# A change to a kernel

A Trainium2 kernel in raw Bass. Each change is traced through the code before it is run; then its result is given, and at the end why.

## The inputs

From the reference program:

~~~python
D_MODEL = 1024
BATCH = 1
SEQ = 256
DEPTH = 1
HEAD_DIM = 64
MIX_WIDTH = D_MODEL
RWKV_WIDTH = MIX_WIDTH // 2
MOBA_WIDTH = MIX_WIDTH - RWKV_WIDTH
RWKV_HEADS = RWKV_WIDTH // HEAD_DIM
MOBA_HEADS = MOBA_WIDTH // HEAD_DIM
DECAY_LORA = max(32, int(round(1.8 * D_MODEL ** 0.5 / 32)) * 32)
AAA_LORA = max(32, int(round(1.8 * D_MODEL ** 0.5 / 32)) * 32)
GATE_LORA = max(32, int(round(0.6 * D_MODEL ** 0.8 / 32)) * 32)
RWKV_LN_EPS = 64e-5
RWKV_PROJ = 3 * RWKV_WIDTH + DECAY_LORA + AAA_LORA + GATE_LORA
MOBA_PROJ = 3 * MOBA_WIDTH
IN_COLS = RWKV_PROJ + MOBA_PROJ
MOBA_BLOCK = 256
MOBA_TOPK = 3
MOBA_QUERY_CHUNK = 16
N_EXPERTS = 32
TOP_K = 4
D_FF = D_MODEL
SWIGLU_LIMIT = 7.0
SWIGLU_ALPHA = 1.702
EXPERT_ROWS = 128
NORM_EPS = 1e-6
N_MIXERS = 2
N_MEM = 256
MEM_HEADS = 4
MEM_HD = 64
SB_HEADS = 12
SB_HD = 64
SB_BLOCK = 128
HG_HEADS = 6
HG_DK = 128
HG_DV = 128
HG_CHUNK = 64
D_FF_2 = 4 * D_MODEL
D_MIX = SB_HEADS * SB_HD + MEM_HEADS * MEM_HD
LN_EPS = 1e-5
def setup_inputs(seed=0):
    out = dict(first_inputs(seed))
    for name, value in second_inputs(seed + 1).items():
        if name != "x":
            out[name + "_2"] = value
    return out
def setup_inputs(seed=0):
    import zlib
    import numpy as np
    out = dict(_drawn_inputs(seed))
    spreads = {}
    factors = {'norm1_g': 3.438,
     'rwkv_w_up': 8.0,
     'rwkv_k_k': 25.269,
     'rwkv_k_a': 3.539,
     'rwkv_ln_g': 18.589,
     'rwkv_ln_b': 45.591,
     'q_norm_g': 8.0,
     'k_norm_g': 8.0,
     'b_router': 30.878,
     'b_gate_up': 62.231,
     'b_down': 64.0,
     'ln_ffn_b_2': 2.782,
     'norm2_g': 4.894}
    for name, (base, spread) in spreads.items():
        noise = np.random.default_rng([zlib.crc32(name.encode()), seed]).standard_normal(out[name].shape)
        drawn = base * np.exp(spread * noise) if base else spread * noise
        out[name] = __import__('jax').numpy.asarray(drawn.astype(out[name].dtype))
    for name, factor in factors.items():
        out[name] = (out[name] * factor).astype(out[name].dtype)
    return out
~~~

## The kernel

This version passes the check below. Parts that the changes do not touch are left out, as marked.

~~~python
from contextlib import ExitStack
import math
import numpy as np
import concourse.bass as bass
from concourse import mybir
F32 = mybir.dt.float32
I32 = mybir.dt.int32
ALU = mybir.AluOpType
ACT = mybir.ActivationFunctionType
AX = mybir.AxisListType
P = 128
D = 1024
T = 256
KT = D // P
TT = T // P
# ... lines 16 to 21 left out
FF = 1024
# ... lines 23 to 29 left out
RING = 9
PRO_RING = 4
FILL = [4, 5, 6, 7, 0, 1, 8, 2, 3]
POST_SLOTS = [7, 0, 1, 8]
SLOT = 4096
UNROLL = 3
CHUNKS_E = 6
N_MOE = E_N * CHUNKS_E
TOP_K = 4
N_ITEM = E_N + (T * TOP_K - 1) // CAP + 1
N_PRO = 22
LEVELS = [1, 2, 4, 8, 16, 32, 64]
ROW = {}
_r = 0
for _name, _n in [("b_ada", 48), ("c", 8), ("norm1_g", 8), ("norm2_g", 8), ("mu", 15), ("w0", 4), ("a0", 4),
                  ("k_k", 4), ("k_a", 4), ("r_k", 4), ("ln_g", 4), ("ln_b", 4), ("qn", 1), ("kn", 1)]:
    ROW[_name] = _r
    _r += _n
N_ROWS = _r
ROW2 = {"lnm_g": N_ROWS, "lnm_b": N_ROWS + 8, "lnf_g": N_ROWS + 16, "lnf_b": N_ROWS + 24}
N_ROWS2 = 32
N_FIRST = ROW["norm2_g"]
MILESTONES = {
    "tensor": [
        "par_turned", "xss", "mod_turned", "par2_turned", "lora_w", "lora_a", "lora_g", "kkss", "bonss", "qkss", "vturned",
        "biki_turned", "shift_0", "shift_1", "wsh_spread", "logits", "ranks",
    ],
# ... lines 57 to 68 stand in the diff
    def __init__(self, eng, sem):
        self.eng, self.sem, self.n = eng, sem, 0
    def add(self, ins):
        self.n += 1
        ins.then_inc(self.sem, 1)
    def wait(self):
        self.eng.wait_ge(self.sem, self.n)
    def link(self, ins):
        self.add(ins)
        self.wait()
def build(nc, a, out):
    ctx = ExitStack()
    with ctx:
        def sb(name, shape, dt=F32):
            return ctx.enter_context(nc.sbuf_tensor(name, shape, dt))
        sems = {}
        def S(name):
            if name not in sems:
                sems[name] = ctx.enter_context(nc.semaphore(name))
            return sems[name]
        passed = {e: 0 for e in MILESTONES}
        def mark(name):
            e = next(e for e in MILESTONES if name in MILESTONES[e])
            assert MILESTONES[e][passed[e]] == name, (e, name)
            passed[e] += 1
            return S(f"{e}_milestones"), 1
        def at(name):
            e = next(e for e in MILESTONES if name in MILESTONES[e])
            return S(f"{e}_milestones"), MILESTONES[e].index(name) + 1
        ring = sb("ring", [P, RING, SLOT])
# ... lines 99 to 127 left out
        ln_st = sb("ln_st", [P, TT, 2, 6])
        ln_mv = sb("ln_mv", [P, TT, 2])
# ... lines 130 to 148 left out
        hT = ring[:, 8, 0:KT * T].rearrange("p (k t) -> p k t", k=KT)
        tok = sb("tok", [P, TT, D])
        yT = sb("yT", [P, KT, T])
        work = sb("work", [P, 6560])
        psum = ctx.enter_context(nc.psum_tensor("psum", [P, 8, 512], F32))
        def B(i):
            return psum[:, i, :]
        ws = ring[:, 4:8, :].rearrange("p a b -> p (a b)")
        def view(base, off, shape):
            n = int(np.prod(shape))
            v = base[:, off:off + n]
            if len(shape) == 1:
                return v
            names = "abcd"[:len(shape)]
            kw = {names[i]: shape[i] for i in range(len(shape))}
            return v.rearrange(f"p ({' '.join(names)}) -> p {' '.join(names)}", **kw)
        hT_f = hT[:, :, :].rearrange("p a b -> p (a b)")
        tok_f = tok[:, :, :].rearrange("p a b -> p (a b)")
        work_f = work[:, :]
# ... lines 168 to 182 left out
        praw = [view(work_f, 0, [4, T + 1]), view(work_f, 1028, [4, T + 1])]
        qk = view(work_f, 2056, [8, T])
        vm = view(work_f, 4104, [TT, RW])
        s0 = view(work_f, 5128, [RT, HD])
        bonus = view(work_f, 5384, [RT, T])
# ... lines 188 to 190 left out
        sc_p = [view(work_f, 0, [2, 3 * P]), view(ring[:, 8, :], 0, [2, 3 * P])]
        pt_p = view(work_f, 768, [2, 3 * P])
        ktr = [view(ws, 0, [8, 2 * P]), view(ws, 12032, [8, 2 * P])]
        atr = [view(ws, 2048, [8, P]), view(ws, 14080, [8, P])]
        y_inv = [view(ws, 3072, [8, HD]), view(work_f, 4096, [8, HD])]
        rr, uu = view(ws, 9984, [8, HD]), view(ws, 10496, [8, HD])
        diag = [view(work_f, 1024 * c, [8, HD]) for c in range(2)]
        off = [view(work_f, 1024 * c + 512, [8, HD]) for c in range(2)]
        bt = [view(work_f, 2048 + 512 * c, [8, HD]) for c in range(2)]
        x_inv = [view(work_f, 3072, [8, HD]), view(ws, 15104, [8, HD])]
        xt_inv = [view(work_f, 3584, [8, HD]), view(ws, 15616, [8, HD])]
        w2 = view(work_f, 4608, [8, HD])
# ... lines 203 to 207 left out
        wl = view(work_f, 2056, [3, RW])
        b_down = view(work_f, 0, [D])[0:E_N, :]
# ... lines 210 to 213 left out
        ada_last = [view(work_f, o, [512]) for o in (3072, 4736)]
        mod_acc = ([ring[:, 8, KT * T + 512 * i:KT * T + 512 * (i + 1)] for i in range(4)]
                   + [sb("mod_acc4", [P, 512])[:, :]])
        x2sq = view(work_f, 1024, [KT, T])
        shift_d = view(work_f, 5384, [KT, P])
        act = view(work_f, 2048, [4, 2, CAP])
        act_tm = view(work_f, 2560, [512])
        xe = view(work_f, 3072, [4, 2, CAP])
        ended = yT[0:1, 2:8, :].rearrange("p a b -> p (a b)").rearrange("p (g e) -> p g e", g=N_ITEM)
        x_tm = yT[:, 0:2, :].rearrange("p a b -> p (a b)")
        ye = view(work_f, 3584, [512])
        sel = view(work_f, 4096, [TT, CAP])
        selw = view(work_f, 4224, [TT, 2, CAP])
        selT = view(work_f, 4480, [T])
        gt = view(work_f, 4736, [512])
        ut = view(work_f, 5248, [512])
        sgm = view(work_f, 5760, [512])
        one_e = view(work_f, 6272, [CAP])
        bgu = sb("bgu", [P, 512])[:, :]
        mem_tok = view(ws, 9984, [TT, D])
        memT = view(tok_f, 0, [KT, T])
        ws2 = ring[:, 3:7, :].rearrange("p a b -> p (a b)")
        sbq = view(ws2, 0, [6, T])
        sbk = view(ws2, 1536, [6, T])
        sbv = view(ws2, 3072, [TT, SB_W])
        qm = view(ws2, 4608, [2, T])
        ms = view(ws2, 5120, [4, T])
        mpt = view(ws2, 6144, [4, T])
        ee = [view(ws2, 7168 + 1024 * i, [2, 512]) for i in range(2)]
        sp = [view(ws2, 9216 + 1024 * i, [2, 512]) for i in range(2)]
        ln_rows = [view(ws2, 11264 + 1024 * j, [D]) for j in range(4)]
# ... lines 245 to 250 stand in the diff
        def by_four(v):
            return v.rearrange("p (c q) -> p q c", c=4)
        def chunk_cols(w, c0, n):
            return w[:, c0:c0 + n].rearrange("(k p) n -> p k n", p=P)
        W_IN = [(1536, LORA), (512, 512), (0, 512), (1024, 512), (1824, 512), (2336, 512), (2848, 512)]
        MOBA_SMALL = [16, 52]
        PRO = ([("ada", i) for i in range(4)] + [("in", 0), ("in", 1)]
               + [v for i in range(5) for v in (("ada", 4 + i), ("in", 2 + i))]
               + [("mem", 0), ("ada", 9), ("out", 0), ("out", 1), ("ada", 10), ("ada", 11)])
        assert len(PRO) == N_PRO
        def pos(kind, i):
            return PRO.index((kind, i))
        def on_dve(n):
            return PRO[n][0] == "ada" and 4 <= PRO[n][1] < 9
        def halves_before(n):
            return 2 * sum(not on_dve(x) for x in range(n))
        def ada_rows(s):
            return ring[:, s, :].rearrange("p (k n) -> p k n", k=2)
        def pro_slot(n):
            return (n + 2) % PRO_RING
        def slot8(s, n=512):
            return ring[:, s, 0:KT * n].rearrange("p (k n) -> p k n", k=KT)
        def moe_slot(m):
            return FILL[m % RING]
        W_SB = [[(2304, T), (0, T)], [(768, 512)], [(256, 512)], [(1280, 512)], [(1792, 512)]]
        N_POST = len(W_SB) + 2 + 8 + 8
        def moe_loads(s):
            return sum(moe_slot(m) == s for m in range(N_MOE))
        def post_slot(n):
            return POST_SLOTS[n % 4]
        def post_count(n):
            return sum(len(W_SB[x]) if x < len(W_SB) else 1 for x in range(n % 4, n + 1, 4))
        block = ctx.enter_context(nc.Block())
        @block.sync
        def _(sp_):
# ... lines 286 to 292 left out
            load(tok[:, :, :], a["x"][0].rearrange("(i p) d -> p i d", p=P), S("x_in"))
            for n in range(N_PRO):
# ... lines 295 to 305 left out
                elif kind == "in":
                    c0, w = W_IN[i]
                    load(slot8(s, w), chunk_cols(a["w_in"][0], c0, w), S(f"pro_in{s}"))
# ... lines 309 to 322 left out
            def moe_src(e, j):
                if j < 4:
                    h, c0 = j // 2, 2 * (j % 2)
                    return a["w_gate_up"][0, e, 512 * h:512 * (h + 1), :].rearrange(
                        "(p c) n -> p c n", c=4)[:, c0:c0 + 2, :]
                return a["w_down"][0, e, 512 * (j - 4):512 * (j - 3), :].rearrange("(p c) n -> p c n", c=4)
            def moe_src_dyn(e, j):
                if j < 4:
                    h, c0 = j // 2, 2 * (j % 2)
                    return a["w_gate_up"][0, bass.ds(e, 1), 512 * h:512 * (h + 1), :].rearrange(
                        "o (p c) n -> p (o c) n", c=4)[:, c0:c0 + 2, :]
                return a["w_down"][0, bass.ds(e, 1), 512 * (j - 4):512 * (j - 3), :].rearrange(
                    "o (p c) n -> p (o c) n", c=4)
            def moe_dst(m):
                s, j = moe_slot(m), m % CHUNKS_E
                return ring[:, s, :].rearrange("p (k n) -> p k n", k=2 if j < 4 else 4)
            for m in range(RING):
# ... lines 340 to 346 left out
                load(moe_dst(m), moe_src(m // CHUNKS_E, m % CHUNKS_E), S(f"moe_in{moe_slot(m)}"))
# ... lines 348 to 357 left out
            with sp_.Fori(0, full) as i:
                for c in range(step):
# ... lines 360 to 363 left out
                    load(moe_dst(m), moe_src_dyn(i * UNROLL + m // CHUNKS_E, m % CHUNKS_E),
                         S(f"moe_in{moe_slot(m)}"))
            for c in range(full * step, N_MOE - RING):
# ... lines 367 to 370 left out
                load(moe_dst(m), moe_src(m // CHUNKS_E, m % CHUNKS_E), S(f"moe_in{moe_slot(m)}"))
            g_early = last_of(E_N - 2)
            g = last_of(E_N - 1)
            for n in range(N_POST):
                s = post_slot(n)
# ... lines 376 to 385 left out
                else:
                    sp_.wait_ge(S("down_used"), 2 * (n - 18))
                if n < 5:
                    c = 0
                    for c0, w in W_SB[n]:
                        load(slot8(s)[:, :, c:c + w], chunk_cols(a["w_in_sb_2"][0], c0, w), S(f"moe_in{s}"))
                        c += w
                elif n < 7:
                    load(slot8(s), chunk_cols(a["w_out_2"][0], 512 * (n - 5), 512), S(f"moe_in{s}"))
                elif n < 15:
                    load(slot8(s), chunk_cols(a["w_up_2"][0], 512 * (n - 7), 512), S(f"moe_in{s}"))
                else:
                    r0 = 512 * (n - 15)
                    load(ring[:, s, :].rearrange("p (k n) -> p k n", k=4),
                         a["w_down_2"][0, r0:r0 + 512, :].rearrange("(k p) n -> p k n", p=P), S(f"moe_in{s}"))
            for i in range(TT):
                for h in range(2):
                    sp_.wait_ge(S("out_ready"), 2 * i + h + 1)
                    nc.sync.dma_start(out[0, i * P:(i + 1) * P, 512 * h:512 * (h + 1)],
                                      tok[:, i, 512 * h:512 * (h + 1)]).then_inc(S("out_stored"), 16)
            sp_.wait_ge(S("out_stored"), 16 * 4)
        @block.gpsimd
        def _(g):
# ... lines 409 to 430 left out
            ch.wait()
# ... lines 432 to 456 left out
            ch.wait()
# ... lines 458 to 464 left out
            ch.wait()
# ... lines 466 to 489 left out
        def _(pe):
# ... lines 491 to 497 left out
            for b in range(4):
                for k in (2 * b, 2 * b + 1):
                    for i in range(TT):
                        last = tr(bank2(4 + b)[:, k % 2, i * P:(i + 1) * P], tok[:, i, k * P:(k + 1) * P])
# ... lines 502 to 533 left out
            def mod_sum(x, bank, c0):
                pe.wait_ge(S("mod_acc"), x - 3)
                for j in range(4):
                    last = mm(B(bank)[:, c0 + j:c0 + j + 1], mod_acc[x - 4][:, j * P:(j + 1) * P], ones[:, 0:1],
                              start=True, stop=True)
                last.then_inc(S("mod_sum"), 1)
            def proj(n, job):
# ... lines 541 to 543 left out
                for half in range(2):
                    if job >= 4:
                        pe.wait_ge(S("proj_copied"), job - 3)
                    bank = 1 + job % 4
                    if job == 1:
                        pe.wait_ge(S("memT_ready"), 4)
                    for jj in range(2):
                        j = 2 * half + jj
# ... lines 552 to 554 left out
                        for k in range(KT):
                            last = mm(bank2(bank)[0:m, jj, :], w[:, k, j * P:j * P + m], hT[:, k, :],
                                      start=k == 0, stop=k == KT - 1)
                    last.then_inc(S("halves_used"), 1)
                    job += 1
                return job
            pe.wait_ge(*at("h_ready"))
            pe.wait_ge(S("h_ready_d"), 1)
            job = 0
            for n in (4, 5, 6):
                job = proj(n, job)
# ... lines 566 to 578 left out
            job = proj(7, job)
# ... lines 580 to 592 left out
            for n in (8, 9):
                if n == 8:
                    pe.wait_ge(*at("g_copied"))
                job = proj(n, job)
            def vm_rows(half, ks):
                for k in ks:
                    last = mm(B([1, 4][half]), hT[:, k, half * P:(half + 1) * P], slot8(pro_slot(pos("in", 6)))[:, k, :],
                              start=k == 0, stop=k == KT - 1)
                return last
            def qk_spread(pair, bank):
                for jj in range(2):
                    mm(bank2(bank)[:, jj, :], bc16[0:16, 4 * pair + 2 * jj:4 * pair + 2 * jj + 2, :].rearrange(
# ... lines 605 to 725 left out
            def wkv_keys(c, half):
                for q, par_, m, p0 in heads:
                    if m // 2 == half:
# ... lines 729 to 856 left out
            def w_out_part(n, half, ks):
                for jj in range(2):
                    j = 2 * half + jj
                    for k in ks:
                        last = mm(bank2(4 + 2 * (n - 18) + half)[:, jj, :], slot8(pro_slot(pos("out", n - 18)))[:, k, j * P:(j + 1) * P],
                                  yT[:, k, :], start=k == 4 and jj == 0, stop=k == 3, skip_group_check=True)
# ... lines 863 to 896 left out
            pe.wait_ge(*at("shift_out"))
# ... lines 898 to 916 left out
            def gather(g):
                pe.wait_ge(S("e_sel"), g)
                for ti in range(TT):
                    for h in range(2):
                        last = mm(B(0)[CAP * h:CAP * (h + 1), :], sel[:, ti, :],
                                  tok[:, ti, 512 * h:512 * (h + 1)], start=ti == 0, stop=ti == TT - 1)
# ... lines 923 to 952 left out
            def expert(pieces, landed, passes):
                slots = [moe_slot(m) for m in pieces]
                n = pe.value_load(passes, min_val=1, max_val=T // CAP)
                with pe.Fori(0, n):
# ... lines 957 to 966 left out
                    def gate_up(k, u):
                        w = ring[:, slots[k // 2], :].rearrange("p (k n) -> p k n", k=2)
                        for h in range(2):
                            c0 = FF * u + 512 * h
                            ins = mm(B(1 + u)[CAP * h:CAP * (h + 1), :], xe[:, k % 4, k // 4, :],
                                     w[:, k % 2, c0:c0 + 512], start=False, stop=k == KT - 1)
# ... lines 973 to 1000 left out
                    for k in range(KT):
                        if k % 4 == 0:
                            landed(4 + k // 4)
                        w = ring[:, slots[4 + k // 4], :].rearrange("p (k n) -> p k n", k=4)
# ... lines 1005 to 1011 left out
            with pe.Fori(0, rounds) as i:
                for j in range(UNROLL):
                    pieces = range(CHUNKS_E * j, CHUNKS_E * (j + 1))
                    def landed(c):
                        m = pieces[c]
                        pe.wait_ge(S(f"moe_in{moe_slot(m)}"), i * (16 * per_round) + 16 * (m // RING + 1))
                    expert(pieces, landed, npass[0:1, bass.ds(i * UNROLL + j, 1)])
            for e in range(rounds * UNROLL, E_N):
                pieces = range(CHUNKS_E * e, CHUNKS_E * (e + 1))
                def landed(c):
                    pe.wait_ge(S(f"moe_in{moe_slot(pieces[c])}"), 16 * (pieces[c] // RING + 1))
# ... lines 1023 to 1027 left out
            def arrived2(n):
                pe.wait_ge(S(f"moe_in{post_slot(n)}"), 16 * (moe_loads(post_slot(n)) + post_count(n)))
            def post_w(n):
                return slot8(post_slot(n))
# ... lines 1032 to 1037 left out
            def lin_rows(j, n, c0):
                b = job_bank(j)
                arrived2(n)
                for jj in range(2):
                    for k in range(KT):
                        if j == 0 and jj == 0:
                            pe.wait_ge(S("x3"), k + 1)
                        last = mm(bank2(b)[:, jj, :], post_w(n)[:, k, c0 + jj * P:c0 + (jj + 1) * P], xT[:, k, :],
# ... lines 1046 to 1102 left out
            for b in range(4):
                for jj in range(2):
                    for i in range(TT):
                        k = 2 * b + jj
                        last = tr(B(2 + b)[:, (i * 2 + jj) * P:(i * 2 + jj + 1) * P], xT[:, k, i * P:(i + 1) * P])
# ... lines 1108 to 1143 left out
            arrived2(4)
# ... lines 1145 to 1163 left out
            for i in range(TT):
                for h in range(2):
                    if i == 0:
                        arrived2(5 + h)
# ... lines 1168 to 1174 left out
                    if i == 1 and h == 0:
                        pe.wait_ge(S("ln_xn"), 2)
                        for k in range(KT):
                            last = tr(B(k // 4)[:, (k % 4) * P:(k % 4 + 1) * P], tok[:, 0, k * P:(k + 1) * P])
                        last.then_inc(S("ln_turned"), 1)
            def up_first(job, i):
                for jj in range(2):
                    for k in range(KT):
                        if job == 0 and jj == 0 and i == 1:
                            pe.wait_ge(S("x4_d" if k & 2 else "x4_a"), k // 4 * 2 + k % 2 + 1)
                        c0 = (2 * job + jj) * P
                        last = mm(bank2(job)[:, jj, i * P:(i + 1) * P], post_w(7)[:, k, c0:c0 + P],
                                  xT[:, k, i * P:(i + 1) * P], start=k == 0, stop=k == KT - 1)
                return last
            arrived2(7)
            pe.wait_ge(S("x4_first"), 1)
            up_first(0, 0)
            for k in range(KT):
                if k % 4 == 0:
                    pe.wait_ge(S("ln_xn"), 3 + k // 4)
                last = tr(B(2 + k // 2)[:, (k % 2) * P:(k % 2 + 1) * P], tok[:, 1, k * P:(k + 1) * P])
                if k % 2 == 1:
                    last.then_inc(S("ln_turned"), 1)
            up_first(1, 0)
            for job in range(2):
                up_first(job, 1).then_inc(S("up_done"), 1)
            job = 2
            for n in range(8, 15):
                arrived2(n)
                w = post_w(n)
                for half in range(2):
                    if job >= 4:
                        pe.wait_ge(S("up_read"), job - 3)
                    b = job % 4
                    for jj in range(2):
                        for k in range(KT):
                            c0 = (2 * half + jj) * P
                            last = mm(bank2(b)[:, jj, :], w[:, k, c0:c0 + P], xT[:, k, :],
# ... lines 1213 to 1241 stand in the diff
            A = nc.scalar.activation
            def dma(dst, src, sem):
                nc.scalar.dma_start(dst, src).then_inc(sem, 16)
            def rows(name):
                v = a[name]
                v = v[0] if len(v.shape) == 2 else v[0].rearrange("a b -> (a b)")
                return v.rearrange("(r c) -> r c", c=P)
            n_dma = 0
            for name, key in [("c", "c"), ("b_ada", "b_ada"), ("norm1_g", "norm1_g")]:
                src = rows(key)
                dma(prow[ROW[name]:ROW[name] + src.shape[0], :], src, S("par_first_in"))
            ac.wait_ge(S("pool_stage"), 1)
            for name, key in [("norm2_g", "norm2_g"),
                              ("w0", "rwkv_w0"), ("a0", "rwkv_a0"), ("k_k", "rwkv_k_k"), ("k_a", "rwkv_k_a"),
                              ("r_k", "rwkv_r_k"), ("ln_g", "rwkv_ln_g"), ("ln_b", "rwkv_ln_b")]:
                src = rows(key)
                dma(prow3[ROW[name] - N_FIRST:ROW[name] - N_FIRST + src.shape[0], :], src, S("par_in"))
                n_dma += 1
            mu = a["rwkv_mu"]
            r0 = ROW["mu"] - N_FIRST
            dma(prow3[r0:r0 + 14, :], mu[0, 0:14 * P].rearrange("(r c) -> r c", c=P), S("par_in"))
            dma(prow3[r0 + 14:r0 + 15, 0:32], mu[:, 14 * P:14 * P + 32], S("par_in"))
            n_dma += 2
            for name, key in [("qn", "q_norm_g"), ("kn", "k_norm_g")]:
                for c0 in (0, HD):
                    dma(prow3[ROW[name] - N_FIRST:ROW[name] - N_FIRST + 1, c0:c0 + HD], a[key], S("par_in"))
# ... lines 1268 to 1273 left out
            ch.link(A(par[:, 0:N_FIRST], B(1)[:, 0:N_FIRST], ACT.Copy))
            A(sigc[:, :], par[:, ROW["c"]:ROW["c"] + KT], ACT.Sigmoid).then_inc(*mark("sigc_ready"))
            for n, b in enumerate((4, 6)):
                ac.wait_ge(S("x_turned"), b - 3)
                A(xT[:, 2 * (b - 4):2 * (b - 4) + 2, :], bank2(b), ACT.Copy).then_inc(S("xcopy_a"), 1)
# ... lines 1279 to 1283 left out
            A(ada_sb, B(0), ACT.Copy).then_inc(S("ada_copied"), 1)
            ac.wait_ge(*at("par2_turned"))
            A(par[:, N_FIRST:N_ROWS + N_ROWS2], B(1)[:, N_FIRST:N_ROWS + N_ROWS2], ACT.Copy)
# ... lines 1287 to 1291 left out
            job = 0
            def proj_copies(dsts):
                nonlocal job
                for dst in dsts:
                    ac.wait_ge(S("halves_used"), 2 * 4 + job + 1)
                    b = 1 + job % 4
                    if dst.shape[0] < P:
                        last = A(dst, B(b)[0:dst.shape[0], 0:T], ACT.Copy)
                    elif len(dst.shape) == 3:
                        last = A(dst, bank2(b), ACT.Copy)
                    else:
                        last = A(dst, B(b), ACT.Copy)
                    last.then_inc(S("proj_copied"), 1)
                    job += 1
# ... lines 1306 to 1328 left out
            for j in range(2):
                last = A(gT[:, 2 * j:2 * j + 2, :], bank2(5 + j), ACT.Copy)
# ... lines 1331 to 1335 left out
            for j in range(4):
                ac.wait_ge(S("halves_used"), 2 * 4 + job + 1)
                A(qk[:, 2 * j:2 * j + 2, :], bank2(1 + job % 4), ACT.Copy)
                A(yT[:, 2 * j:2 * j + 2, :], bank2(1 + job % 4), ACT.Square).then_inc(S("proj_copied"), 1)
                job += 1
# ... lines 1341 to 1353 left out
            A(vm[:, 0, :], B(1), ACT.Copy).then_inc(S("proj_copied"), 1)
            def rwkv_tokens():
                ac.wait_ge(S("halves_used"), 2 * 10 + 2)
                A(vm[:, 1, :], B(4), ACT.Copy).then_inc(S("proj_copied"), 1)
                ac.wait_ge(*at("vturned"))
                A(vtok[:, 0, :], B(5), ACT.Copy)
                A(vtok[:, 1, :], B(6), ACT.Copy).then_inc(*mark("vtok_ready"))
                ac.wait_ge(*at("biki_turned"))
                A(bitok, B(3), ACT.Copy, scale=-1.0)
                A(kitok, B(4), ACT.Copy).then_inc(*mark("biki_tok"))
            def ada_copy(x, bank):
                ac.wait_ge(S("halves_used"), halves_before(pos("ada", x)) + 2)
                A(ada_last[x % 2] if x >= 10 else ada_late, B(bank), ACT.Copy).then_inc(S("ada_copied"), 1)
            def moba_exp(i):
                ac.wait_ge(S("moba_m"), i + 1)
                o = MOBA_SMALL[i % 2]
                for par_ in range(2):
                    for ti in range(TT):
                        v = sc_p[i % 2][:, par_, 0:P] if ti == 0 else sc_p[i % 2][:, par_, P:3 * P]
                        c0 = o + ti * 2 + par_
                        last = A(v, v, ACT.Exp, bias=small[:, c0:c0 + 1], scale=ATT_SCALE,
                                 accum_out=small[:, c0 + 4:c0 + 5])
# ... lines 1376 to 1379 left out
            for i in range(RT):
                ac.wait_ge(S("moba_t"), i + 1)
                A(pt_p[:, 0, :], B(3)[:, 0:3 * P], ACT.Copy)
                A(pt_p[:, 1, :], B(4)[:, 0:3 * P], ACT.Copy).then_inc(S("moba_tc"), 1)
# ... lines 1384 to 1386 left out
                A(yT[:, 4 + i, :], B(5)[:, 0:T], ACT.Copy).then_inc(S("moba_oc"), 1)
                if i % 2:
                    ac.wait_ge(S("halves_used"), 2 * 11 + i // 2 + 1)
                    A((km, vmem)[i // 2][:, :, :], bank2(6), ACT.Copy).then_inc(S("mem_kv"), 1)
            def q8(v, n=8):
                return v.rearrange("p (q t) -> p q t", q=n)
            for c in range(TT):
                ac.wait_ge(S("kk_scores"), c + 1)
                for par_ in range(2):
                    last = A(diag[c][:, 4 * par_:4 * par_ + 4, :], q8(B([0, 6][c] + par_)[:, 0:T], 4), ACT.Copy)
                last.then_inc(S("kk_out"), 1)
                for par_ in range(2):
                    last = A(off[c][0:HD, 4 * par_:4 * par_ + 4, :], q8(B([0, 6][c] + par_)[0:HD, T:2 * T], 4), ACT.Copy)
                last.then_inc(S("kk_out"), 1)
            lv = [(4, 5, 6), (0, 1, 7)]
            for l in range(1, 6):
                for c in range(TT):
# ... lines 1404 to 1406 left out
                    A(y_inv[c], q8(B(lv[c][0])), ACT.Copy).then_inc(S(f"y_copied{c}"), 1)
# ... lines 1408 to 1414 left out
            for c in range(TT):
                ac.wait_ge(S("r_done"), c + 1)
                A(rr[:, 0:4, :], q8(B(2)[:, 0:T], 4), ACT.Copy).then_inc(S("rr_a"), 1)
# ... lines 1418 to 1420 left out
                A(uu, q8(B(0)), ACT.Copy).then_inc(S("w_copied"), 1)
# ... lines 1422 to 1424 left out
                A(w2[HD:P, :, :], q8(B(1)[HD:P, :]), ACT.Copy).then_inc(S("w_copied"), 1)
                ac.wait_ge(S("yo_done"), c + 1)
                A(yT[:, 0:RT, c * P:(c + 1) * P], q8(B(4), RT), ACT.Copy).then_inc(S("yo_copied"), 1)
# ... lines 1428 to 1431 left out
            for h in range(2):
                ac.wait_ge(*at(f"shift_{h}"))
                A(tok[:, 0, 512 * h:512 * (h + 1)], B(h), ACT.Copy)
                last = A(tok[:, 1, 512 * h:512 * (h + 1)], B(h), ACT.Copy)
            last.then_inc(*mark("shift_out"))
# ... lines 1437 to 1449 left out
            last.then_inc(*mark("prob_e"))
            ada_copy(10, 6)
            ada_copy(11, 7)
            def x_out(g):
                ac.wait_ge(S("e_gather"), g)
                A(by_four(x_tm), B(0).rearrange("p (q c) -> p q c", c=4), ACT.Copy).then_inc(S("e_xtm"), 1)
            def xe_out(g):
                ac.wait_ge(S("e_xturn"), g)
                A(xe.rearrange("p c h s -> p (c h s)"), B(0), ACT.Copy).then_inc(S("e_xe"), 1)
# ... lines 1459 to 1464 left out
            with ac.Fori(0, total) as g:
# ... lines 1466 to 1469 left out
                A(act.rearrange("p c h s -> p (c h s)"), B(3), ACT.Copy).then_inc(S("e_actT"), 1)
                xe_out(g + 2)
                ac.wait_ge(S("e_down"), g * 2 + 2)
                A(ye, B(3), ACT.Copy).then_inc(S("e_ye"), 1)
# ... lines 1474 to 1479 left out
            def lin_a(j, dst, scale):
                ac.wait_ge(S("lin_done"), j + 1)
                A(dst, bank2(j % 2), ACT.Copy, scale=scale).then_inc(S("lin_a"), 1)
# ... lines 1483 to 1501 left out
            def mem_turned_out(i):
                ac.wait_ge(S("mem_t"), i + 1)
                A(mpt.rearrange("p (a b) t -> p a (b t)", a=2), psum[:, 6:8, :], ACT.Copy).then_inc(S("mem_tc"), 1)
            def mem_values_out(i):
                ac.wait_ge(S("mem_o"), i + 1)
                A(yT[:, 6 + i, :], B(6)[:, 0:T], ACT.Copy).then_inc(S("mem_oc"), 1)
# ... lines 1508 to 1510 left out
            for b in range(2):
                ac.wait_ge(S("x3_turned"), b + 1)
                A(x3t[:, :, 2 * b * P:(2 * b + 2) * P], B(2 + b).rearrange("p (i x) -> p i x", i=2), ACT.Copy,
# ... lines 1514 to 1530 left out
            stay(5)
            mem_values_out(1)
            weights(5)
            ch.link(A(small[:, 9:10], small[:, 0:1], ACT.Sqrt))
            for i in range(0, 6, 2):
                ac.wait_ge(S("sb_o"), i + 1)
                A(yT[:, i, :], B([0, 1, 6, 7, 2, 3][i])[:, 0:T], ACT.Copy).then_inc(S("sb_oc_a"), 1)
            def ln_root(n):
                ac.wait_ge(S("ln_stat"), n + 1)
                i = n % TT
                A(ln_r[:, i:i + 1], ln_mv[:, i, 1:2], ACT.Sqrt, bias=small[:, 2:3]).then_inc(S("ln_root"), 1)
            def x4_out(k, i):
                g0, b0 = ROW2["lnm_g"] + k, ROW2["lnm_b"] + k
                src = B(k // 4)[:, (k % 4) * P:(k % 4 + 1) * P] if i == 0 else B(2 + k // 2)[:, (k % 2) * P:(k % 2 + 1) * P]
                return A(xT[:, k, i * P:(i + 1) * P], src, ACT.Identity,
                         bias=par[:, b0:b0 + 1], scale=par[:, g0:g0 + 1])
            ln_root(0)
            ac.wait_ge(S("ln_turned"), 1)
            for k in range(KT):
                last = x4_out(k, 0)
            last.then_inc(S("x4_first"), 1)
            ln_root(1)
            for k in (0, 1, 4, 5):
                ac.wait_ge(S("ln_turned"), 2 + k // 2)
                x4_out(k, 1).then_inc(S("x4_a"), 1)
            for job in range(16):
                ac.wait_ge(S("up_done"), job + 1)
# ... lines 1558 to 1563 stand in the diff
        def _(ve):
            ch = Chain(ve, S("dve_chain"))
            V = nc.vector
            def col(name, m, n=1):
                r = (ROW if name in ROW else ROW2)[name]
                return par[:, r + m:r + m + n]
            ch.add(V.memset(small[:, 0:1], 1e-6))
            ch.add(V.memset(small[:, 1:2], 64e-5))
            ch.add(V.memset(small[:, 2:3], 1e-5))
            V.memset(small[:, 3:64], 0.0).then_inc(*mark("eps_ready"))
            for n, b in enumerate((5, 7)):
                ve.wait_ge(S("x_turned"), b - 3)
                V.tensor_copy(xT[:, 2 * (b - 4):2 * (b - 4) + 2, :], bank2(b)).then_inc(S("xcopy_d"), 1)
            ve.wait_ge(S("xcopy_d"), 2)
            V.tensor_tensor(hT[:, 2:4, :], xT[:, 2:4, :], xT[:, 2:4, :], ALU.mult)
            V.tensor_tensor(hT[:, 6:8, :], xT[:, 6:8, :], xT[:, 6:8, :], ALU.mult).then_inc(*mark("xsq_d"))
            ve.wait_ge(*at("sigc_ready"))
            V.tensor_tensor(silc, col("c", 0, KT).unsqueeze(2).broadcast_to([P, KT, 32]),
                            sigc[:, :].unsqueeze(2).broadcast_to([P, KT, 32]), ALU.mult)\
                .then_inc(*mark("silc_ready"))
            ve.wait_ge(S("rs_ready"), 1)
            ch.link(V.reciprocal(rstd[:, :], rstd[:, :]))
            ve.wait_ge(S("xcopy_a"), 2)
            rb = rstd[:, :].unsqueeze(1).broadcast_to([P, KT, T])
            V.tensor_tensor(hT[:, :, :], xT[:, :, :], rb, ALU.mult).then_inc(S("xn_ready"), 1)
            def ada_sum(n, bank):
# ... lines 1590 to 1606 left out
            def mix_chunk(pr, dst, mu0, widths, copied):
# ... lines 1608 to 1612 left out
                ch.add(V.tensor_tensor(k2[:, 0:full, :], pr[:, 0:full, 0:T], pr[:, 0:full, 1:T + 1], ALU.subtract))
                if full < n:
                    w = widths[-1]
                    ch.add(V.tensor_tensor(k2[0:w, full, :], pr[0:w, full, 0:T], pr[0:w, full, 1:T + 1],
                                           ALU.subtract))
                ch.wait()
                for j, w in enumerate(widths):
                    last = V.scalar_tensor_tensor(out=dst[0:w, j, :], in0=k2[0:w, j, :],
                                                  scalar=par[0:w, ROW["mu"] + mu0 + j:ROW["mu"] + mu0 + j + 1],
                                                  in1=pr[0:w, j, 1:T + 1], op0=ALU.mult, op1=ALU.add)
# ... lines 1623 to 1651 left out
            ch.wait()
            qf = q_cum.rearrange("p m (c t) -> p (m c) t", c=TT)
            ch.link(V.tensor_copy(qmid[:, :], qf[:, :, 63]))
            ch.link(V.tensor_tensor(qf, qf, qmid[:, :].unsqueeze(2).broadcast_to([P, RT * TT, P]), ALU.subtract))
            V.tensor_tensor(sg, q_cum, sg, ALU.subtract).then_inc(*mark("q_ready"))
# ... lines 1657 to 1665 left out
            for m in range(RT):
                ch.add(V.tensor_scalar(k2[:, m, :], aT[:, m, :], 1.0, col("k_a", m), ALU.subtract, ALU.mult))
            ch.wait()
# ... lines 1669 to 1696 left out
            def moba_max(i):
# ... lines 1698 to 1705 left out
                ch.wait()
                ch.add(V.tensor_reduce(small[:, o + 8:o + 10], sc[:, :, 0:P], AX.X, ALU.max))
                ch.add(V.tensor_reduce(small[:, o + 10:o + 12], sc[:, :, P:3 * P], AX.X, ALU.max))
                ch.wait()
# ... lines 1710 to 1741 left out
            for c in range(TT):
# ... lines 1743 to 1749 left out
                ch.wait()
# ... lines 1751 to 1757 left out
            for l in range(1, 6):
                for c in range(TT):
                    ve.wait_ge(S(f"xtp{c}"), l)
                    if l < 5:
                        ve.wait_ge(S(f"xp{c}"), l)
                        V.tensor_tensor(x_inv[c], x_inv[c], q8(B(lv[c][2])), ALU.subtract).then_inc(S(f"x_ready{c}"), 1)
                    V.tensor_tensor(xt_inv[c], xt_inv[c], q8(B(lv[c][1])), ALU.subtract).then_inc(S(f"xt_ready{c}"), 1)
# ... lines 1765 to 1772 left out
            for c in range(TT):
# ... lines 1774 to 1777 left out
                if c == 0:
# ... lines 1779 to 1783 left out
                    ch.wait()
# ... lines 1785 to 1789 left out
                V.tensor_tensor(uu[HD:P, :, :], uu[HD:P, :, :], q8(B(5)[HD:P, :]), ALU.subtract)\
# ... lines 1791 to 1809 left out
            w_sh = view(work_f, 1024, [KT, E_N])
# ... lines 1811 to 1815 left out
            for b in range(4):
# ... lines 1817 to 1820 left out
                for jj in range(2):
                    k = 2 * b + jj
                    last = V.scalar_tensor_tensor(out=xT[:, k, :], in0=bank2(4 + b)[:, jj, :],
# ... lines 1824 to 1831 left out
            ch.wait()
            for i in range(TT):
                ch.add(V.max(top8[:, i, :], logit[:, i, :]))
            ch.wait()
# ... lines 1836 to 1839 left out
            ch.wait()
# ... lines 1841 to 1843 left out
            ch.wait()
# ... lines 1845 to 1847 left out
            ch.wait()
            ch.link(V.tensor_tensor(selm[:, :, :], selm[:, :, :], posm[:, :, :], ALU.mult))
            V.tensor_tensor(selm[:, :, :], selm[:, :, :], wt[:, :, :], ALU.add).then_inc(*mark("sel_mask"))
            for i in range(TT):
                for h in range(2):
                    v = tok[:, i, 512 * h:512 * (h + 1)]
# ... lines 1854 to 1876 left out
            ve.wait_ge(*at("prob_e"))
# ... lines 1878 to 1886 left out
            ch.wait()
# ... lines 1888 to 1907 left out
            ch.link(V.tensor_tensor(item_p[:, :], iota[0:1, 0:N_ITEM], item_f[:, :], ALU.subtract))
# ... lines 1909 to 1970 left out
            for b in range(2, 4):
                ve.wait_ge(S("x3_turned"), b + 1)
                V.tensor_scalar(x3t[:, :, 2 * b * P:(2 * b + 2) * P], B(2 + b).rearrange("p (i x) -> p i x", i=2),
# ... lines 1974 to 1996 left out
            def half(v, h):
                return v[:, 512 * h:512 * (h + 1)]
            def ln_stats(i, h):
                z = half(tok[:, i, :], h)
                ch.link(V.tensor_tensor(z, B(4 + 2 * i + h), half(x3t[:, i, :], h), ALU.add))
                ch.link(V.bn_stats(ln_st[:, i, h, :], z))
                if h:
                    V.bn_aggr(ln_mv[:, i, :], ln_st[:, i, :, :].rearrange("p a b -> p (a b)")).then_inc(S("ln_stat"), 1)
            def ln_inverse(n):
                i = n % TT
                ve.wait_ge(S("ln_stat"), n + 1)
                ve.wait_ge(S("ln_root"), n + 1)
                ch.link(V.reciprocal(ln_r[:, i:i + 1], ln_r[:, i:i + 1]))
            ve.wait_ge(S("x3t_a"), 2)
            ve.wait_ge(S("x3t_d"), 2)
            for i in range(TT):
                for h in range(2):
                    ve.wait_ge(S("mix_done"), 2 * i + h + 1)
                    ln_stats(i, h)
                ln_inverse(i)
                for h in range(2):
                    V.tensor_scalar(half(tok[:, i, :], h), half(tok[:, i, :], h), ln_mv[:, i, 0:1], ln_r[:, i:i + 1],
                                    ALU.subtract, ALU.mult).then_inc(S("ln_xn"), 1)
            for k in (2, 3, 6, 7):
                ve.wait_ge(S("ln_turned"), 2 + k // 2)
                V.tensor_scalar(xT[:, k, P:T], B(2 + k // 2)[:, (k % 2) * P:(k % 2 + 1) * P], col("lnm_g", k),
                                col("lnm_b", k), ALU.mult, ALU.add).then_inc(S("x4_d"), 1)
            ve.wait_ge(S("ln_xn"), 4)
            ve.wait_ge(S("ln_rows_in"), 16 * 4)
            for i in range(TT):
                ch.add(V.scalar_tensor_tensor(out=x3t[:, i, :], in0=tok[:, i, :], scalar=ALPHA, in1=ln_rows[0],
                                              op0=ALU.mult, op1=ALU.mult))
            ch.wait()
# ... lines 2030 to 2044 stand in the diff
                    ch.link(V.scalar_tensor_tensor(out=z, in0=z, scalar=ln_mv[:, i, 0:1], in1=half(ln_rows[2], h),
# ... lines 2046 to 2051 stand in the diff
    import concourse.bacc as bacc
    from concourse.bass_utils import run_bass_kernel_spmd
    nc = bacc.Bacc("TRN2", target_bir_lowering=False, num_devices=1, dynamic_dma_scratch_size=1024)
    arrays, aps = {}, {}
    for name, value in inputs.items():
        if name in _UNUSED:
            continue
        v = np.ascontiguousarray(value)
        arrays["in_" + name] = v
        aps[name] = nc.dram_tensor("in_" + name, v.shape, F32, kind="ExternalInput").ap()
    out = nc.dram_tensor("out_0", (1, T, D), F32, kind="ExternalOutput").ap()
    build(nc, aps, out)
    r = run_bass_kernel_spmd(nc, [arrays], core_ids=[0])
    return r.results[0]["out_0"]
~~~

## The check

Each version is built for the chip and then run in the instruction-level simulator with its race detector on. The run must end, and the outputs must be finite and agree with the reference within bounds. A version can fail by a data race, a semaphore race, a deadlock, NaN or inf, wrong values, a read of memory that it has not written, or a refusal by the build. The simulator fills memory that was never written with NaN and refuses most reads of bytes that still belong to an earlier tile.

## Change 1, to the kernel above

~~~diff
--- before.py
+++ after.py
@@ -57,12 +57,14 @@
     "scalar": [
         "sigc_ready", "h_ready", "tanh_ready", "gate_sig", "sg_ready", "a_ready", "kksq",
         "g_copied", "kk_norm", "decays", "fac_ready", "qk_rs", "vtok_ready", "biki_tok",
-        "shift_out", "prob_e",
+        "shift_out", "prob_e", "p1_copied",
     ],
     "vector": [
         "eps_ready", "xsq_d", "silc_ready", "mods_ready", "kk_raw", "q_ready", "fac_arg",
         "kk_ready", "rk_ready", "biki_ready", "qk_inv", "bonus_ready", "cen_ready", "y_ready",
         "shift_ready", "wsh_ready", "zeroed", "lbias_out", "neg_max", "sel_mask", "wt_ready", "npass_ready",
+        "hid_s0", "hid_s1", "hid_s2", "hid_s3", "hid_s4", "hid_s5", "down_t0", "hid_s6", "down_t1", "hid_s7",
+        "down_t2", "down_t3", "down_t4", "down_t5", "down_t6", "down_t7",
     ],
 }
 class Chain:
@@ -245,6 +247,15 @@
         hid = view(ws2, 0, [32, T])
         fr = view(ws2, 8192, [2, 2, T])
         dd = [view(work_f, 1024 * i, [2, 512]) for i in range(6)]
+        hid_p = hid.rearrange("p (q a) t -> p q a t", a=2)
+        s2m, s3m, s4m = [view(work_f, 2048 * j, [16, P]) for j in range(3)]
+        spare = ring[:, 2, :]
+        t_odd = [view(ws2, c0, [2, 512]) for c0 in (9216, 10240, 15360)]
+        t_even = [view(spare, 1024 * j, [2, 512]) for j in range(3)]
+        wino = [t_even, t_odd]
+        p1_out = view(ws2, 8192, [512])
+        u2, u4 = view(spare, 3072, [512]), view(spare, 3584, [512])
+        P_BANK = {1: 4, 6: 5, 5: 6, 2: 7, 3: 0, 7: 1, 4: 2}
         x3t = tok[:, :, :]
         def bank2(i):
             return B(i).rearrange("p (a b) -> p a b", a=2)
@@ -1213,29 +1224,37 @@
                                       start=k == 0, stop=k == KT - 1)
                     last.then_inc(S("up_done"), 1)
                     job += 1
-            def down_piece(n):
-                return ring[:, post_slot(n), :].rearrange("p (k n) -> p k n", k=4)
-            for n in range(15, 21):
-                arrived2(n)
-                for kk_ in range(4):
-                    k = 4 * (n - 15) + kk_
-                    pe.wait_ge(S("up_read"), k // 2 + 1)
-                    for i in range(TT):
-                        for h in range(2):
-                            last = mm(B(4 + 2 * i + h), hid[:, k, i * P:(i + 1) * P],
-                                      down_piece(n)[:, kk_, 512 * h:512 * (h + 1)], start=k == 0, stop=False)
-                    if kk_ % 2:
-                        last.then_inc(S("down_used"), 1)
+            def down_piece(t):
+                return ring[:, post_slot(15 + t), :].rearrange("p (q a h n) -> p q a h n", q=2, a=2, h=2)
+            def down_product(q, pr):
+                t, jj = q // 2, q % 2
+                w, (t1, t2, t4) = down_piece(t), wino[t % 2]
+                x, y = {1: (hid_p[:, q, 0, 0:P], w[:, jj, 0, 0, :]),
+                        2: (hid_p[:, q, 1, 0:P], w[:, jj, 1, 0, :]),
+                        3: (s4m[:, q, :], w[:, jj, 1, 1, :]),
+                        4: (hid_p[:, q, 1, P:T], t4[:, jj, :]),
+                        5: (hid_p[:, q, 0, P:T], t1[:, jj, :]),
+                        6: (s2m[:, q, :], t2[:, jj, :]),
+                        7: (s3m[:, q, :], w[:, jj, 0, 1, :])}[pr]
+                return mm(B(P_BANK[pr]), x, y, start=q == 0, stop=q == 15)
+            for t in range(6):
+                arrived2(15 + t)
+                pe.wait_ge(*at(f"down_t{t}"))
+                pe.wait_ge(*at(f"hid_s{t}"))
+                for q in (2 * t, 2 * t + 1):
+                    for pr in P_BANK:
+                        if q == 0 and pr in (3, 7, 4):
+                            pe.wait_ge(S("up_relu"), {3: 13, 7: 14, 4: 15}[pr])
+                        last = down_product(q, pr)
+                    last.then_inc(S("down_used"), 1)
             arrived2(21)
             arrived2(22)
-            pe.wait_ge(S("up_read"), 16)
-            for i in range(TT):
-                for h in range(2):
-                    for k in range(24, 32):
-                        last = mm(B(4 + 2 * i + h), hid[:, k, i * P:(i + 1) * P],
-                                  down_piece(15 + k // 4)[:, k % 4, 512 * h:512 * (h + 1)],
-                                  start=False, stop=k == 31)
-                    last.then_inc(S("down_done"), 1)
+            pe.wait_ge(*at("down_t7"))
+            pe.wait_ge(*at("hid_s7"))
+            for pr in P_BANK:
+                for q in range(12, 16):
+                    last = down_product(q, pr)
+                last.then_inc(S("down_done"), 1)
         @block.scalar
         def _(ac):
             ch = Chain(ac, S("act_chain"))
@@ -1558,6 +1577,9 @@
                 if job >= 2:
                     ac.wait_ge(S("up_read"), job - 1)
                 A(fr[:, job % 2, :, :], bank2(job % 4), ACT.Relu).then_inc(S("up_relu"), 1)
+            ac.wait_ge(S("up_read"), 16)
+            ac.wait_ge(S("down_done"), 1)
+            A(p1_out, B(P_BANK[1]), ACT.Copy).then_inc(*mark("p1_copied"))
             ln_root(2)
             ln_root(3)
         @block.vector
@@ -2030,15 +2052,50 @@
             for i in range(TT):
                 ch.add(V.scalar_tensor_tensor(out=x3t[:, i, :], in0=ln_rows[1], scalar=ALPHA, in1=x3t[:, i, :],
                                               op0=ALU.mult, op1=ALU.add))
+            def hidden_sums(t):
+                qs = slice(2 * t, 2 * t + 2)
+                a11, a12 = hid_p[:, qs, 0, 0:P], hid_p[:, qs, 1, 0:P]
+                a21, a22 = hid_p[:, qs, 0, P:T], hid_p[:, qs, 1, P:T]
+                ve.wait_ge(S("up_read"), 2 * t + 2)
+                ch.link(V.tensor_tensor(s3m[:, qs, :], a11, a21, ALU.subtract))
+                V.tensor_tensor(a21, a21, a22, ALU.add)
+                ch.link(V.tensor_tensor(s2m[:, qs, :], a22, s3m[:, qs, :], ALU.subtract))
+                V.tensor_tensor(s4m[:, qs, :], a12, s2m[:, qs, :], ALU.subtract).then_inc(*mark(f"hid_s{t}"))
+            def weight_sums(t):
+                n = 15 + t
+                w = ring[:, post_slot(n), :].rearrange("p (q a h n) -> p q a h n", q=2, a=2, h=2)
+                b11, b12, b21, b22 = w[:, :, 0, 0, :], w[:, :, 0, 1, :], w[:, :, 1, 0, :], w[:, :, 1, 1, :]
+                t1, t2, t4 = wino[t % 2]
+                ve.wait_ge(S(f"moe_in{post_slot(n)}"), 16 * (moe_loads(post_slot(n)) + post_count(n)))
+                if t >= 2:
+                    ve.wait_ge(S("down_used"), 2 * (t - 1))
+                ch.link(V.tensor_tensor(t1, b12, b11, ALU.subtract))
+                V.tensor_tensor(b12, b22, b12, ALU.subtract)
+                ch.link(V.tensor_tensor(t2, b22, t1, ALU.subtract))
+                V.tensor_tensor(t4, b21, t2, ALU.subtract).then_inc(*mark(f"down_t{t}"))
             for job in range(16):
                 ve.wait_ge(S("up_relu"), job + 1)
                 V.tensor_tensor(hid[:, 2 * job:2 * job + 2, :], fr[:, job % 2, :, :], fr[:, job % 2, :, :], ALU.mult)\
                     .then_inc(S("up_read"), 1)
+                if job % 2:
+                    hidden_sums(job // 2)
+                if job == 12:
+                    weight_sums(0)
+                if job == 14:
+                    weight_sums(1)
+            for t in range(2, 8):
+                weight_sums(t)
             ch.wait()
-            for i in range(TT):
-                for h in range(2):
-                    ve.wait_ge(S("down_done"), 2 * i + h + 1)
-                    ln_stats(i, h)
+            def add_product(n, pr, i, h):
+                z = half(x3t[:, i, :], h)
+                ve.wait_ge(S("down_done"), n)
+                return V.tensor_tensor(z, B(P_BANK[pr]), z, ALU.add)
+            def down_stats(n, pr, i, h, whole):
+                ch.link(add_product(n, pr, i, h))
+                ch.link(V.bn_stats(ln_st[:, i, h, :], half(tok[:, i, :], h)))
+                if whole:
+                    V.bn_aggr(ln_mv[:, i, :], ln_st[:, i, :, :].rearrange("p a b -> p (a b)")).then_inc(S("ln_stat"), 1)
+            def down_out(i):
                 ln_inverse(TT + i)
                 for h in range(2):
                     z = half(tok[:, i, :], h)
@@ -2046,6 +2103,23 @@
                                                    op0=ALU.subtract, op1=ALU.mult))
                     V.scalar_tensor_tensor(out=z, in0=z, scalar=ln_r[:, i:i + 1], in1=half(ln_rows[3], h),
                                            op0=ALU.mult, op1=ALU.add).then_inc(S("out_ready"), 1)
+            ve.wait_ge(*at("p1_copied"))
+            ch.link(add_product(1, 1, 0, 0))
+            ve.wait_ge(S("down_done"), 2)
+            ch.link(V.tensor_tensor(u2, B(P_BANK[6]), p1_out, ALU.add))
+            ch.add(V.tensor_tensor(half(x3t[:, 1, :], 0), half(x3t[:, 1, :], 0), u2, ALU.add))
+            ve.wait_ge(S("down_done"), 3)
+            ch.link(V.tensor_tensor(u4, B(P_BANK[5]), u2, ALU.add))
+            for i in range(TT):
+                ch.add(V.tensor_tensor(half(x3t[:, i, :], 1), half(x3t[:, i, :], 1), u4, ALU.add))
+            ch.wait()
+            down_stats(4, 2, 0, 0, False)
+            down_stats(5, 3, 0, 1, True)
+            down_out(0)
+            down_stats(6, 7, 1, 1, False)
+            ch.link(add_product(6, 7, 1, 0))
+            down_stats(7, 4, 1, 0, True)
+            down_out(1)
 N_PAR_DMA = 8 + 2 + 4 + 4
 _UNUSED = ("w_in_hg_2", "lower_bounds_2", "hg_norm_g_2")
 def kernel(**inputs):
~~~

### Trace

1. Hunks in order.
- Milestones: scalar gains `p1_copied`; vector gains `hid_s0..7` and `down_t0..7`.
- Views: `hid_p`; `s2m/s3m/s4m` in `work` 0..6144; `t_odd` in `ws2` at 9216, 10240, 15360; `t_even`, `u2`, `u4` in ring slot 2; `p1_out` in `ws2` 8192..8704; `P_BANK` uses banks 4, 5, 6, 7, 0, 1, 2.
- PE: four accumulators become seven products; `up_read` waits give way to `down_t`, `hid_s`, `up_relu` waits; `down_used` per q, `down_done` 7 times.
- ACT: copy of bank 4 into `p1_out`.
- DVE: `hidden_sums`, `weight_sums`, `add_product`, `down_stats`, `down_out`.
- DVE: the final combination.

2. Mark order. The loop emits `hid_s0..5` at jobs 1..11, `down_t0` at 12, `hid_s6` at 13, `down_t1` at 14, `hid_s7` at 15, then `down_t2..7`. This equals the list, so the assert in `mark` holds.

3. Algebra. Hidden index is k = 2q + a. Weight row r0 + (q a)·128 + p gives k = 4t + 2jj + a, the same pairing.
- s3 = A11−A21; `a21` becomes S1 = A21+A22; s2 = A22−A11+A21 = S1−A11; s4 = A12−S2.
- t1 = B12−B11; `b12` becomes T3 = B22−B12; t2 = B22−t1; t4 = B21−t2.
- P1 = A11·B11, P2 = A12·B21, P3 = S4·B22, P4 = A22·(B21−T2), P5 = S1·T1, P6 = S2·T2, P7 = S3·T3.
- C11 = P1+P2. C12 gets `u4` = P5+P6+P1, plus P3. C22 gets `u4`+P7. C21 gets `u2`+P7+P4, the sign being folded into t4.
- Scalar test for C21 with A22 = 1 and the rest 0: S1 = S2 = 1, S3 = 0, so C21 = T2 + B21 − T2 = B21, as required.
- `down_done` counts 1..7 follow products 1, 6, 5, 2, 3, 7, 4, matching the arguments of `add_product` and `down_stats`.

4. Space and overlaps. `s4m` ends at 6144 of 6560. `t_odd` fills 9216..11264 and 15360..16384; `ln_rows` hold 11264..15360, so nothing overlaps and the end of `ws2` (4·4096) is exact. Slot 2 holds 3·1024 + 2·512 = 4096. No tensor is added. Slot 2 is not in `POST_SLOTS`. In the final stage `tok` is no longer written through `ln_stats`, but `x3t` is the same tensor.

5. In-place writes on DVE. Does `a21 += a22` overtake the read of `a21`? `ch.link` on the `s3m` line waits for that read to end. The following link waits for `s2m`, which reads only `a22` and `s3m`. The `a21` write carries no increment of its own; PE reads it after `hid_s{t}`, attached two instructions later on the same queue. The Trainium skill, "PSUM — Partial Sum Buffer", calls the VectorE queue strict FIFO and says attached updates fire on completion; a linked instruction also lies between. The `b12` rewrite has the same form. `ve.wait_ge(S("up_read"), 2 * t + 2)` orders the `hid` writes before the sums read them.

6. Banks. Banks 0, 1, 2 were last read by ACT at jobs 12, 13, 14; the waits on `up_relu` 13, 14, 15 match products 3, 7, 4. Bank 3 is unused by the products. Banks 4..7 were read by `ln_stats`, earlier on DVE than `down_t0`; bank 4 was last read by ACT's `x4_out`, which PE awaits through `x4_a` in `up_first`. Each group has `start=q == 0` in a bank of its own. ACT reads bank 4 after `down_done` 1, DVE after `p1_copied`, so the two never meet there. Every DVE instruction has at most one PSUM input.

7. Deadlock in the up loop? `weight_sums(0)` at job 12 needs post piece 15, slot `POST_SLOTS[3]` = 8, last holding piece 11 (jobs 8, 9). `weight_sums(1)` at job 14 needs piece 16 in slot 7, last holding piece 12 (jobs 10, 11). The SP waits for these loads are in lines 376 to 385, left out. From job 4 on, PE's up jobs need `up_read` job−3 and, through `arrived2`, the loads of their own weights. Nothing printed forms a cycle.

8. Slot reuse in t = 0..5. The printed wait is `down_used ≥ 2 * (n - 18)`. Piece 19 (t = 4) needs 2, given by q = 0, 1 of t = 0; piece 22 needs 8. PE gives 2 per t after waiting on `down_t{t}`, so DVE's reads and writes of the slot also precede the reload. For `wino[t % 2]`, t = 2 waits for `down_used ≥ 2` (t = 0 done), and t = 6 for 10 (t = 4 done).

9. Last trip. `weight_sums(7)` waits for `down_used ≥ 12`; t = 0..5 supply 12 exactly, and t = 5 was the last reader of `t_odd`. PE then waits on `down_t7`, which implies `down_t6`. For q = 12..15, t = 6 uses `t_even` and t = 7 `t_odd`, both written. The counts close with no cycle.

10. `p1_out` over `fr`. ACT waits for `up_read ≥ 16`, so DVE has finished reading `fr`. ACT's own Relu writes to `fr` were awaited by DVE through `up_relu` before those reads.

11. Old tenants. `s2m..s4m` cover `dd` and expert buffers; `t_odd` covers `sp`; slot 2 held expert weights. The first new write comes after `up_relu` 2, which follows PE's `up_done`, itself after all attention and expert matmuls. ACT's `sb_oc_a` and `x4_out` come earlier on ACT than that Relu. Each region is written in full before PE reads it.

12. `x3t` updates. The `ch.add` preparations finish at the `ch.wait()` after the weight loop. `x3t[0,0] += P1` is linked. `u2` is linked before its readers. The `ch.add` into `x3t[1,0]` precedes the linked `u4`, whose wait counts both. The two `u4` additions end at `ch.wait()`.

13. Statistics. For tile 1, `ln_st[:, 1, 1]` is written first, then half 0 gets P7 (linked), P4 (linked), `bn_stats` (linked), and `bn_aggr` reads both halves. `ln_stat` reaches 3 for tile 0 and 4 for tile 1, as `ln_root(2)` and `ln_root(3)` expect. ACT passes `p1_copied` before `ln_root(2)`, needing only `down_done` 1. `out_ready` rises in the order (0,0), (0,1), (1,0), (1,1), the order SP stores.

14. Operands and precision. `a11` is [128, 2, 128] with step 512; `b11` is [128, 2, 512] with step 2048, both inside a partition row of `ring`. All inputs start at partition 0. Everything is fp32, so the extra sums add only rounding-sized error.

15. Weighing. No fault was reached. The riskiest new accesses are the unlinked in-place writes to `a21` and `b12`, which PE reads; they are covered by `pe.wait_ge(*at(f"hid_s{t}"))` and `pe.wait_ge(*at(f"down_t{t}"))`, with the linked instruction between. The residual risk is a race report there. The forecast is a pass.

Verdict before the run: it passes the check (chance of passing: 80 in 100).

### Result

The version passed the check. It also gave the right result on a Trainium2 chip.

## Why change 1 passed

A near version failed with a data race:

~~~text
PsumBankConflict: PSUM bank conflict (core 0): Activation READ(psum) and the earlier DVE READ(psum) both use PSUM bank 4, partitions 0-31, and nothing orders them: the earlier instruction is DVE instruction #751 and engine Activation is only synchronized with DVE instructions through #750.
Prior Instruction I-4938 : DVE TensorTensor wait:S[down_done]>=1 out=[dt.float32@tok_set:[[2048, 128], [1, 512]]] in=[dt.float32@psum_set+2048:[[4096, 128], [1, 512]], dt.float32@tok_set:[[2048, 128], [1, 512]]] op=AluOpType.add  update:S[dve_chain]++1
[cut]
~~~

From that version to this one:

~~~diff
--- before.py
+++ after.py
@@ -2104,6 +2104,6 @@
                     V.scalar_tensor_tensor(out=z, in0=z, scalar=ln_r[:, i:i + 1], in1=half(ln_rows[3], h),
                                            op0=ALU.mult, op1=ALU.add).then_inc(S("out_ready"), 1)
+            ve.wait_ge(*at("p1_copied"))
             ch.link(add_product(1, 1, 0, 0))
-            ve.wait_ge(*at("p1_copied"))
             ve.wait_ge(S("down_done"), 2)
             ch.link(V.tensor_tensor(u2, B(P_BANK[6]), p1_out, ALU.add))
~~~

The weakest place is PSUM bank 4, `P_BANK[1]`, which now has two readers of product 1: ScalarE's `A(p1_out, B(P_BANK[1]), ACT.Copy)` and VectorE's `add_product(1, 1, 0, 0)`. Each waits for `down_done` 1, which orders it after PE but not against the other.

The deciding rule comes from the Trainium skill, "PSUM — Partial Sum Buffer": two engines on one bank × quadrant at once raise a collision error and mostly read wrong data, reads against reads included. The message agrees with it.

The line that keeps the change right is `ve.wait_ge(*at("p1_copied"))` placed before `ch.link(add_product(1, 1, 0, 0))`. The milestone is attached to the copy itself, so VectorE reads bank 4 only after ScalarE has finished.

In the near version the wait stood one line later. It still guarded `p1_out` for `u2`, but left the bank unguarded. The message shows I-4938, a DVE add waiting only on `down_done>=1`, reading `psum_set+2048` (4 · 512 = 2048, bank 4) into `tok`: that is `add_product(1, 1, 0, 0)`. The Activation instruction is cut from the message; it is likely the `p1_out` copy. ScalarE was synchronized with DVE through #750 and the add is #751. The near version on a chip: not run.

The trace in hindsight. Step 6 decided it: ScalarE reads bank 4 after `down_done` 1, VectorE after `p1_copied`.

Step 15 ranked the unlinked writes to `a21` and `b12` as riskiest; the only failure shown nearby is the double read of bank 4, which step 6 closed in one sentence. The pass settles that the race detector accepts those unlinked writes.

Step 7 rested on left-out SP waits. Step 11 argued the old tenants of slot 2 and `work` from expert and attention code that is partly left out. The run ended without a report, which settles both for the check.

To carry over. When a change gives one PSUM bank × quadrant a second reader on another engine, check that one reader, before its own access to the bank, waits on an increment that proves the other's read complete, such as one attached to that read. A shared wait on the matmul's semaphore, or a wait placed only before the use of the SBUF copy, does not order the two.
